# A change to a kernel

A Trainium2 kernel in raw Bass. Each change is traced through the code before it is run; then its result is given, and at the end why.

## The inputs

From the reference program:

~~~python
D_MODEL = 1024
BATCH = 1
SEQ = 128
DEPTH = 1
DEC_BATCH = 1
DEC_SEQ = 2048
PAST_LEN = 256
GRID_W = 64
NA_HEAD_DIM = 64
NA_WIDTH = D_MODEL // 2
NA_HEADS = NA_WIDTH // NA_HEAD_DIM
NA_KH_MAX = 8
NA_KW = 16
NA_QB = 16
NA_KC = min(GRID_W, NA_QB + NA_KW)
HG_DK = 64
HG_DV = 64
HG_WIDTH = D_MODEL // 4
HG_HEADS = HG_WIDTH // HG_DK
HG_CHUNK = 64
POOL_WINDOWS = (2, 4, 8, 16)
POOL_GROUPS = len(POOL_WINDOWS)
POOL_WIDTH = D_MODEL // 4
POOL_GROUP_DIM = POOL_WIDTH // POOL_GROUPS
MIX_WIDTH = NA_WIDTH + HG_WIDTH + POOL_WIDTH
IN_WIDTH = 3 * NA_WIDTH + 5 * HG_WIDTH + POOL_WIDTH
N_EXPERTS = 16
EXPERT_FF = 1024
EC_CAPACITY_FACTOR = 2
CTX_BLOCK = 128
EPS = 1e-6
NEG_BIG = -1e30
kernel_name = 'hybrid_na_hgrn2_pool_ec_diffusion_step'
_drawn_inputs = setup_inputs
def setup_inputs(seed: int = 0) -> dict:
    key = jax.random.key(seed)
    ks = jax.random.split(key, 24)
    D = D_MODEL
    def nrm(k, shape, s=1.0):
        return jax.random.normal(k, shape, jnp.float32) * s
    return {
        'x_prompt': nrm(ks[0], (BATCH, SEQ, D)),
        'x_sample': nrm(ks[1], (DEC_BATCH, DEC_SEQ, D)),
        'cache_na_k': nrm(ks[2], (DEC_BATCH, DEPTH, PAST_LEN, NA_HEADS, NA_HEAD_DIM)),
        'cache_na_v': nrm(ks[3], (DEC_BATCH, DEPTH, PAST_LEN, NA_HEADS, NA_HEAD_DIM)),
        'state_hgrn': nrm(ks[4], (DEC_BATCH, DEPTH, 2, HG_HEADS, HG_DK, HG_DV), 0.5),
        'c': nrm(ks[5], (DEC_BATCH, D)),
        'c_ctx': nrm(ks[6], (D,)),
        'ada_w': nrm(ks[7], (DEPTH, D, 6 * D), 0.5 * D ** -0.5),
        'ada_b': nrm(ks[8], (DEPTH, 6 * D), 0.02),
        'norm_pre_mix': 1.0 + nrm(ks[9], (DEPTH, D), 0.05),
        'norm_post_mix': 1.0 + nrm(ks[10], (DEPTH, D), 0.05),
        'norm_pre_ffn': 1.0 + nrm(ks[11], (DEPTH, D), 0.05),
        'norm_post_ffn': 1.0 + nrm(ks[12], (DEPTH, D), 0.05),
        'w_in': nrm(ks[13], (DEPTH, D, IN_WIDTH), D ** -0.5),
        'w_out': nrm(ks[14], (DEPTH, MIX_WIDTH, D), MIX_WIDTH ** -0.5),
        'na_rpb': nrm(ks[15], (DEPTH, NA_HEADS, 2 * NA_KH_MAX - 1, 2 * NA_KW - 1), 0.5),
        'hg_lb': nrm(ks[16], (DEPTH, 2, HG_WIDTH), 0.5),
        'hg_norm': 1.0 + nrm(ks[17], (DEPTH, HG_WIDTH), 0.05),
        'pool_w': nrm(ks[18], (DEPTH, POOL_GROUPS, POOL_GROUP_DIM, POOL_GROUP_DIM), POOL_GROUP_DIM ** -0.5),
        'pool_scale': 1.0 + nrm(ks[19], (DEPTH, POOL_WIDTH), 0.05),
        'w_router': nrm(ks[20], (DEPTH, D, N_EXPERTS), D ** -0.5),
        'w_gate': nrm(ks[21], (DEPTH, N_EXPERTS, D, EXPERT_FF), D ** -0.5),
        'w_up': nrm(ks[22], (DEPTH, N_EXPERTS, D, EXPERT_FF), D ** -0.5),
        'w_down': nrm(ks[23], (DEPTH, N_EXPERTS, EXPERT_FF, D), EXPERT_FF ** -0.5),
    }
def setup_inputs(seed=0):
    import zlib
    import numpy as np
    out = dict(_drawn_inputs(seed))
    spreads = {}
    factors = {'state_hgrn': 34.782, 'norm_post_ffn': 4.116, 'hg_norm': 2.873}
    for name, (base, spread) in spreads.items():
        noise = np.random.default_rng([zlib.crc32(name.encode()), seed]).standard_normal(out[name].shape)
        drawn = base * np.exp(spread * noise) if base else spread * noise
        out[name] = __import__('jax').numpy.asarray(drawn.astype(out[name].dtype))
    for name, factor in factors.items():
        out[name] = (out[name] * factor).astype(out[name].dtype)
    return out
~~~

## The kernel

This version passes the check below. Parts that the changes do not touch are left out, as marked.

~~~python
import numpy as np
import concourse.bass as bass
from concourse import mybir
from contextlib import ExitStack
F32 = mybir.dt.float32
F32R = mybir.dt.float32r
BF16 = mybir.dt.bfloat16
I32 = mybir.dt.int32
ALU = mybir.AluOpType
ACT = mybir.ActivationFunctionType
AX = mybir.AxisListType
P = 128
D = 1024
KD = D // P
N_LAT, N_CTX = 2048, 128
TILES = (N_LAT + N_CTX) // P
LAT_TILES = N_LAT // P
CTX_TILE = LAT_TILES
N_TOK = TILES * P
PAST = 256
HD = 64
NA_W, HG_W, POOL_W = 512, 256, 256
# ... lines 23 to 25 left out
E_N, FF = 16, 1024
CAP_LAT, CAP_CTX = 2 * N_LAT // E_N, 2 * N_CTX // E_N
NEG_BIG = -1e30
LAT, CTX = 0, 1
GRID_W, Q_COLS, K_COLS, SKEW_ROWS = 64, 16, 32, 23
# ... lines 31 to 45 left out
    def sb(self, name, shape, dt=F32):
        return self.stack.enter_context(self.nc.sbuf_tensor(name, shape, dt))
    def ps(self, name, shape=(P, 512), dt=F32):
        return self.stack.enter_context(self.nc.psum_tensor(name, list(shape), dt))
    def sem(self, name):
        self.sems.append(self.nc.alloc_semaphore(name))
        return self.sems[-1]
# ... lines 53 to 57 left out
            def _(pool):
                nc.gpsimd.memset(g.ident[:, :], 0.0).then_inc(s_fill, 1)
                nc.gpsimd.memset(g.ones[:, :], 1.0)
                nc.gpsimd.memset(g.eps[:, :], EPS)
                pool.wait_ge(s_fill, 1)
                nc.gpsimd.affine_select(out=g.ident[:, :], in_=g.ident[:, :], compare_op=ALU.not_equal, fill=1.0,
                                        base=0, pattern=[[-1, P]], channel_multiplier=1)
HG_MASKS = 12
POOL_MASKS = 24
MASKS = 2 * HG_MASKS + POOL_MASKS
# ... lines 68 to 70 left out
    sums, after, keep = hg_masks(masks, rev)
    def keep_if(ap, base, cm, pattern):
        link(nc.gpsimd.affine_select(out=ap, in_=ap, compare_op=ALU.is_ge, fill=0.0, base=base,
                                     pattern=pattern, channel_multiplier=cm))
# ... lines 75 to 84 left out
        S = P >> l
# ... lines 86 to 118 left out
    _, prev, nxt = pool_masks(masks)
    def keep_if(ap, base, cm, step):
        link(nc.gpsimd.affine_select(out=ap, in_=ap, compare_op=ALU.is_ge, fill=0.0, base=base,
                                     pattern=[[step, P]], channel_multiplier=cm))
# ... lines 123 to 136 left out
    cur, _, _ = pool_masks(masks)
# ... lines 138 to 144 left out
    link(nc.vector.scalar_tensor_tensor(out=cnt[:, 3, :], in0=cnt[:, 1, :], scalar=float(-w), in1=cnt[:, 2, :],
                                        op0=ALU.add, op1=ALU.add))
# ... lines 147 to 153 left out
def trunk_in(nc, g, a, out, gates, masks_d, q_d, k_d, v_d, hgp, pads, bias_q, bias_k, v_w):
# ... lines 155 to 161 left out
    LOADS, PLACES, H = 3, 3 * KD // 2, KD // 2
# ... lines 163 to 173 left out
        rest = held[:, MASKS * P:]
        band = rest[:, 0:4 * P].rearrange("p (n t) -> p n t", t=P)
        cnt = rest[:, 4 * P:8 * P].rearrange("p (n t) -> p n t", t=P)
# ... lines 177 to 198 left out
        ps = [m.ps(f"hp_ps{i}") for i in range(4)]
# ... lines 200 to 210 left out
        s_w = [m.sem(f"hp_w{i}") for i in range(LOADS)]
# ... lines 212 to 214 left out
        s_flip, s_low, s_ck, s_tab, s_vw = (m.sem("hp_" + x) for x in ("flip", "low", "ck", "tab", "vw"))
# ... lines 216 to 303 left out
        def high(k):
            return ex[:, k % 2, 0:columns(stores[k][0])].bitcast(F32R)
        def low(k):
            return res[:, k % 2, :, :].rearrange("p s c -> p (s c)")[:, 0:columns(stores[k][0])].bitcast(F32R)
# ... lines 308 to 417 left out
                def link(ins):
                    n[0] += 1
                    ins.then_inc(s_pc, 1)
                    pool.wait_ge(s_pc, n[0])
# ... lines 422 to 711 left out
                def link(ins):
                    k[0] += 1
                    ins.then_inc(s_dc, 1)
                    dve.wait_ge(s_dc, k[0])
# ... lines 716 to 817 left out
def hg_pass(nc, g, a, out, hgp, masks_d, rev, o_fwd):
    with Mem(nc) as m:
        hm = m.sb(f"hg_masks{rev}", [P, HG_MASKS, P])
        sums32, after32, keep = hg_masks(hm, rev)
        sums, after = m.sb(f"hg_sums{rev}", [P, 6, P], F32R), m.sb(f"hg_after{rev}", [P, P], F32R)
        order = [CTX_TILE] + (list(range(LAT_TILES))[::-1] if rev else list(range(LAT_TILES)))
        T, NS = len(order), 2 * len(order)
        R = 6
        NEAR, FAR = 2 * P, slice(2 * P, 3 * P)
        slot_lf = 3 if rev else 1
        rows = m.sb(f"hg_rows{rev}", [P, R, 5, HG_W])
# ... lines 829 to 839 left out
        S = [m.sb(f"hg_S{i}{rev}", [P, 2, P]) for i in range(2)]
# ... lines 841 to 845 left out
        pT, pX2, pO, pU = (m.ps(f"hg_p{x}{rev}") for x in ("T", "X2", "O", "U"))
        pA = m.ps(f"hg_pA{rev}", (P, 2, 512))
        pX1 = [m.ps(f"hg_pX1{i}{rev}") for i in range(2)]
        sem = lambda x: m.sem(f"hg_{x}_{rev}")
        s_in = [sem(f"in{i}") for i in range(R)]
        s_init, s_s0, s_masks, s_mr, s_zero = map(sem, ("init", "s0", "masks", "mr", "zero"))
        s_lh, s_ll, s_tr, s_qk, s_x1, s_x2, s_e2, s_exp = map(sem, ("lh", "ll", "tr", "qk", "x1", "x2", "e2", "exp"))
        s_w, s_k, s_a, s_am, s_as, s_o, s_u, s_st, s_oev = map(sem, ("w", "k", "a", "am", "as", "o", "u", "st", "oev"))
# ... lines 854 to 1156 left out
    first = KEY_ROWS * gk
# ... lines 1158 to 1162 left out
def attention(nc, g, a, out, bias_q, bias_k, q_d, k_d, v_d, v_w, sums_d):
    with Mem(nc) as m:
# ... lines 1165 to 1170 left out
        R = 8
        PT = m.sb("at_P", [P, R, 512])
        FQ = m.sb("at_bias_q", [P, 2, 2048])
# ... lines 1174 to 1184 left out
        MX = m.ps("at_MX", (P, 2, 512))
        SB = [m.ps(f"at_SB{i}") for i in range(3)]
        O = [m.ps(f"at_O{i}") for i in range(2)]
        PM = m.ps("at_PM")
        sem = lambda x: m.sem("at_" + x)
# ... lines 1190 to 1192 left out
        s_so = [sem(f"so{i}") for i in range(2)]
        s_log = sem("log")
        s_new, s_one, s_c, s_d, s_cap = map(sem, ("new", "one", "c", "d", "cap"))
# ... lines 1196 to 1247 left out
        def rows_of(h):
            return slice(HD * (h % 2), HD * (h % 2) + HD)
# ... lines 1250 to 1254 left out
        with nc.Block() as block:
# ... lines 1256 to 1342 left out
            def _(pool):
                n = [0]
                def link(ins):
                    n[0] += 1
                    ins.then_inc(s_c, 1)
                    pool.wait_ge(s_c, n[0])
# ... lines 1349 to 1352 left out
                nc.gpsimd.iota(fi[:, :], [[1, K_COLS]], base=0, channel_multiplier=0,
                               allow_small_or_imprecise_dtypes=True).then_inc(s_cap, 1)
# ... lines 1355 to 1408 left out
                def scale(u):
# ... lines 1410 to 1412 left out
                    if u % 5 < J_N:
                        grid = g.mixA[r, h // 2, 0:N_LAT].rearrange("p (r c) -> p r c", c=GRID_W)
                        dst = grid[:, :, Q_COLS * (u % 5):Q_COLS * (u % 5) + Q_COLS]
# ... lines 1416 to 1508 left out
            def _(act):
                def exps(z):
# ... lines 1511 to 1513 left out
                    if is_local(z):
                        act.wait_ge(s_bias, N_LOCAL[z + 1])
                        src = PT[:, z % R, 0:w]
                    else:
                        act.wait_ge(s_st, z + 1)
                        src = SB[z % 3][:, 0:w]
# ... lines 1520 to 1553 left out
            def _(dve):
                n = [0]
                def link(ins):
                    n[0] += 1
                    ins.then_inc(s_d, 1)
                    dve.wait_ge(s_d, n[0])
# ... lines 1560 to 1591 left out
                def block_max(u, i):
# ... lines 1593 to 1596 left out
                    if j == J_N:
                        src, dst, bias = MX[:, 0, 0:P], junk[:, 0, 0:P], FQ[:, 0, 384:384 + P]
                    else:
# ... lines 1600 to 1602 left out
                        src, dst = MX[:, :, 0:w], junk[:, :, 0:w]
# ... lines 1604 to 1627 left out
def mix_and_project(nc, g, a, gates, masks_d, hgp, x1_d, xn_d):
# ... lines 1629 to 1631 left out
    with Mem(nc) as m:
# ... lines 1633 to 1651 left out
        Y = [m.ps(f"op_Y{i}", (P, 2, 512)) for i in range(2)]
        T0, T1 = m.ps("op_T0"), m.ps("op_T1")
        pp, py = m.ps("po_pp", (P, 2, 256)), m.ps("po_py")
        sem = lambda x: m.sem("op_" + x)
        s_w, s_g, s_x, s_mh = sem("w"), sem("g"), [sem("x0"), sem("x1")], sem("mh")
        s_wo, s_wh, s_wl, s_mixh, s_ml = [sem("wo0"), sem("wo1")], sem("wh"), sem("wl"), sem("mix_high"), sem("mix_low")
        s_y, s_q1, s_r1, s_t1, s_x1, s_q2, s_r2, s_xn, s_c = map(sem, ("y", "q1", "r1", "t1", "x1d", "q2", "r2", "xn", "c"))
        s_T, s_ea, s_ed, s_lg, s_mx, s_ex, s_ri, s_af = map(sem, ("T", "ea", "ed", "lg", "mx", "ex", "ri", "af"))
# ... lines 1660 to 1667 left out
        with nc.Block() as block:
# ... lines 1669 to 1717 left out
            def _(pool):
                nc.gpsimd.memset(pw[:, :, :], 0.0).then_inc(s_wz, 1)
                nc.gpsimd.memset(mh[:, :], -0.5).then_inc(s_mh, 1)
                pool.wait_ge(s_mh, 1)
                k = 0
                for t in range(TILES):
                    for i, (done, ready) in enumerate(((s_q1, s_r1), (s_q2, s_r2))):
                        v = st[:, t % 2, i:i + 1]
                        pool.wait_ge(done, t + 1)
                        nc.gpsimd.tensor_scalar(v, v, 1.0 / D, EPS, ALU.mult, ALU.add).then_inc(s_c, 1)
                        k += 1
                        pool.wait_ge(s_c, k)
                        nc.gpsimd.tensor_tensor(v, v, mh[:, :], ALU.pow).then_inc(ready, 1)
            @block.tensor
            def _(pe):
                def means(t):
# ... lines 1734 to 1740 left out
                    for pr in range(2):
# ... lines 1742 to 1751 left out
                        for i, (rows, mat) in enumerate(terms):
                            last = nc.tensor.matmul(pp[:, pr, :].rearrange("p (w t) -> p w t", w=2), rows, mat, start=(i == 0), stop=(i == len(terms) - 1),
                                                    skip_group_check=True)
# ... lines 1755 to 1882 left out
            def _(dve):
# ... lines 1884 to 1951 left out
                for t in range(TILES + 1):
# ... lines 1953 to 1960 left out
                    if t < TILES:
                        normed(t)
                    if t + 5 < LAT_TILES:
# ... lines 1964 to 1973 stand in the diff
        spread, over = m.sb("ch_spread", [P, 3, P]), m.sb("ch_over", [P, 3 * P], BF16)
        same, alike = m.sb("ch_same", [P, E_N]), m.sb("ch_alike", [P, 2, 8, E_N], F32R)
        part, wide = m.sb("ch_part", [P, 2, 2], F32R), m.sb("ch_wide", [P, 2, P])
# ... lines 1977 to 2014 stand in the diff
                    nc.tensor.transpose(pt[:, i * P:(i + 1) * P], g.aff[:, 8 * i:8 * i + 8, :].rearrange("p t e -> p (t e)"), g.ident[:, :])
                nc.tensor.transpose(pt[0:E_N, 2 * P:3 * P], g.aff[:, CTX_TILE, :], g.ident[:, :]).then_inc(s_sp, 1)
                for r in range(BITS):
                    for i in range(2):
                        pe.wait_ge(s_m, 2 * r + i + 1)
                        last = nc.tensor.matmul(pc[:, 2 * i:2 * i + 2], alike[:, i].rearrange("p t e -> p (t e)"), part[:, i, :],
                                                start=True, stop=True, skip_group_check=True)
                    last.then_inc(s_cnt, 1)
                pe.wait_ge(s_wide, 1)
# ... lines 2024 to 2027 left out
                for t in range(LAT_TILES):
                    nc.tensor.matmul(pc[:, 0:E_N], one[:, :], mask[:, t, :], start=(t == 0), stop=(t == LAT_TILES - 1),
                                     skip_group_check=True)
                nc.tensor.matmul(pc[:, E_N:2 * E_N], one[:, :], mask[:, CTX_TILE, :], start=True,
                                 stop=True, skip_group_check=True).then_inc(s_cnt, 1)
                for r, x in enumerate((eq, chosen)):
                    pe.wait_ge(s_m, 2 * BITS + 2 + r)
                    nc.tensor.matmul(pp[:, 0:ALL], before[:, :], x[:, :, :].rearrange("p t e -> p (t e)"), start=True, stop=False,
                                     skip_group_check=True)
                    for d in range(1, LAT_TILES):
# ... lines 2038 to 2053 stand in the diff
                def link(ins):
                    k[0] += 1
# ... lines 2056 to 2063 stand in the diff
                    return x[:, 0:E_N].unsqueeze(1).to_broadcast([P, LAT_TILES, E_N])
                def count(i):
                    f, (n, c) = cand[:, :].bitcast(F32), ((P, slice(0, 2 * P)), (E_N, slice(2 * P, 3 * P)))[i]
                    v = spread[0:n].rearrange("p i t -> p (i t)")[:, c]
                    nc.vector.tensor_scalar(over[0:n, c], v, f[0:n, i:i + 1], 0.0, ALU.is_ge, ALU.add,
                                            accum_out=part[0:n, i, 0:1]).then_inc(s_m, 1)
# ... lines 2070 to 2089 left out
                compare(mask, thr, ALU.is_gt).then_inc(s_m, 1)
                compare(eq, thr, ALU.is_equal).then_inc(s_m, 1)
                dve.wait_ge(s_cnt, BITS + 1)
                nc.vector.tensor_scalar(need[:, 0:E_N], pc[:, 0:E_N], -1.0, float(CAP_LAT), ALU.mult, ALU.add)
                link(nc.vector.tensor_scalar(need[:, E_N:], pc[:, E_N:2 * E_N], -1.0, float(CAP_CTX), ALU.mult, ALU.add))
                dve.wait_ge(s_pre, 1)
                ppv = pp[:, 0:ALL].rearrange("p (t e) -> p t e", e=E_N)
                nc.vector.tensor_tensor(t0[:, 0:LAT_TILES, :], ppv[:, 0:LAT_TILES, :], per_expert(need), ALU.is_lt)
# ... lines 2098 to 2139 stand in the diff
    CHUNKS = 6
    CW = 2 * P
    LOADS, SPLITS = 3, 4
    AHEAD = SPLITS - 1
    UNITS = 2 * CHUNKS
    GROUPS = ((0, P), (P, P), (2 * P, CAP_CTX))
# ... lines 2146 to 2152 stand in the diff
        hs = m.sb("ex_hs", [P, 2, CAP])
# ... lines 2154 to 2223 stand in the diff
                    nc.gpsimd.tensor_copy(sel_out[0:CAP_CTX, 2:3], g.rows[0:CAP_CTX, 2:3, e]).then_inc(s_so, 1)
                    pool.wait_ge(s_so, e + 1)
                    for b in range(2):
                        pool.wait_ge(s_re[b], 3 * e + 3)
                    for i in range(3):
                        n = P if i < 2 else CAP_CTX
                        src = YR[:, i, :] if i < 2 else YC[:, :]
                        pool.indirect_dma_start(ff_d, bass.IndirectOffsetOnAxis(ap=sel_out[0:n, i:i + 1], axis=0), src, None,
                                                compute_op=ALU.add).then_inc(s_sc, 16)
                for e in range(E_N):
                    body(e, e == 0, e == E_N - 1)
                pool.wait_ge(s_sc, 48 * E_N)
# ... lines 2236 to 2240 left out
            def _(pe):
                def inputs(e, first, blocks=range(KD)):
                    pe.wait_ge(s_g, 48 * e + 48)
                    for k in blocks:
                        b = k % 2
                        if k >= 2:
                            pe.wait_ge(s_xe[b], (KD // 2) * e + k // 2)
                        elif not first:
# ... lines 2249 to 2255 stand in the diff
                    for b in range(2):
                        if i == 0:
                            pe.wait_ge(s_ye[b], (DB // 2) * e + DB // 2)
# ... lines 2259 to 2264 left out
                def body(e, first, last):
# ... lines 2266 to 2268 left out
                    for f in range(FB):
                        pe.wait_ge(s_low, UNITS * e + f + 1)
                        _, high, low = unit(f)
                        if f >= 2 or not first:
                            pe.wait_ge(s_h, FB * e + f - 1)
                        for i, ps in enumerate((G, U)):
                            for k in range(KD):
                                mm = product(ps[f % 2][:, 0:CAP], high[:, i, k, :], low[:, i, k, :], xsH[:, k, :], xsL[:, k, :],
                                             k == 0, k == KD - 1)
# ... lines 2278 to 2286 stand in the diff
                        _, high, low = unit(FB + d // 2)
                        c = slice((d % 2) * P, (d % 2 + 1) * P)
                        if d >= 2:
# ... lines 2290 to 2296 stand in the diff
                        if not last and d < KD // 2 - 1:
                            inputs(e + 1, first, (2 * d + 2, 2 * d + 3))
                    if last:
                        for i in range(3):
                            outputs(e, i, KD // 2)
                over_experts(pe, body)
            def rows(e, i, b):
                n = P if i < 2 else CAP_CTX
                dst = YR[:, i, b * 512:(b + 1) * 512] if i < 2 else YC[:, b * 512:(b + 1) * 512]
                return dst, T[b][0:n, :], g.gatev[0:n, i, e:e + 1] if isinstance(e, int) else g.gatev[0:n, i, bass.ds(e, 1)]
            @block.scalar
            def _(act):
# ... lines 2309 to 2320 left out
                def outputs(e, i):
# ... lines 2322 to 2324 left out
                    dst, src, gate = rows(e, i, 0)
                    nc.scalar.activation(dst, src, ACT.Copy, scale=gate).then_inc(s_re[0], 1)
                def high(e, u, first, last):
                    if u >= UNITS:
                        if last:
                            return
                        e, u, first = e + 1, u - UNITS, False
                    q = u // 2
                    act.wait_ge(s_w[q % LOADS], 64 * e + 32 * (q // LOADS) + 32)
                    if u >= SPLITS:
                        act.wait_ge(s_gu, FB * e + u - SPLITS + 1)
                    elif not first:
                        act.wait_ge(s_dn, DB * e - DB + 2 * u + 2)
                    v, h, _ = unit(u)
# ... lines 2339 to 2346 stand in the diff
                        act.wait_ge(s_gu, FB * e + f + 1)
                        if f >= 2 or not first:
                            act.wait_ge(s_h, FB * e + f - 1)
                        nc.scalar.activation(sil[:, f % 2, :], G[f % 2][:, 0:CAP], ACT.Silu).then_inc(s_sil, 1)
# ... lines 2351 to 2367 left out
            def _(dve):
# ... lines 2369 to 2382 left out
                def outputs(e, i):
                    dve.wait_ge(s_ty, 6 * e + 2 * i + 2)
                    if i == 0 and not (isinstance(e, int) and e == 0):
                        dve.wait_ge(s_sc, 48 * e)
                    dst, src, gate = rows(e, i, 1)
                    nc.vector.tensor_scalar(dst, src, gate, None, ALU.mult).then_inc(s_re[1], 1)
                def low(e, u, last):
                    if u >= UNITS and last:
                        return
                    dve.wait_ge(s_high, UNITS * e + u + 1)
                    v, h, l = unit(u % UNITS)
# ... lines 2394 to 2401 stand in the diff
                        dve.wait_ge(s_sil, FB * e + f + 1)
                        if f == 0 and not first:
                            dve.wait_ge(s_dn, DB * e)
                        nc.vector.tensor_tensor(hs[:, f % 2, :], sil[:, f % 2, :], U[f % 2][:, 0:CAP], ALU.mult).then_inc(s_hv, 1)
                        dve.wait_ge(s_hv, FB * e + f + 1)
                        nc.vector.tensor_copy(hsH[:, f, :], hs[:, f % 2, :]).then_inc(s_hh, 1)
                        dve.wait_ge(s_hh, FB * e + f + 1)
# ... lines 2409 to 2414 stand in the diff
                        if d % 2 == 0:
                            low(e, FB + AHEAD + d // 2, last)
                        else:
# ... lines 2418 to 2420 left out
                            nc.vector.tensor_copy(yT[:, d, :], Y[1][:, 0:CAP]).then_inc(s_ye[1], 1)
# ... lines 2422 to 2427 left out
def finish(nc, g, gates, x1_d, ff_d, out):
    R = 4
    with Mem(nc) as m:
# ... lines 2431 to 2435 left out
        sem = lambda x: m.sem("fi_" + x)
        s_g, s_mh, s_q, s_c, s_r, s_t, s_y = map(sem, ("g", "mh", "q", "c", "r", "t", "y"))
# ... lines 2438 to 2442 left out
            def _(sp):
                sp.dma_start(G2[:, :, :], gates[1].partition_broadcast(P)).then_inc(s_g, 16)
                for t in range(TILES):
                    if t >= R:
                        sp.wait_ge(s_y, t - R + 1)
                    sp.dma_start(ff[:, t % R, :], ff_d[t * P:(t + 1) * P, :]).then_inc(s_in[t % R], 16)
                    sp.dma_start(x1[:, t % R, :], x1_d[t * P:(t + 1) * P, :]).then_inc(s_in[t % R], 16)
            @block.gpsimd
            def _(pool):
                nc.gpsimd.memset(mh[:, :], -0.5).then_inc(s_mh, 1)
                pool.wait_ge(s_mh, 1)
                for t in range(TILES):
                    v = st[:, t:t + 1]
                    pool.wait_ge(s_q, t + 1)
                    nc.gpsimd.tensor_scalar(v, v, 1.0 / D, EPS, ALU.mult, ALU.add).then_inc(s_c, 1)
                    pool.wait_ge(s_c, t + 1)
                    nc.gpsimd.tensor_tensor(v, v, mh[:, :], ALU.pow).then_inc(s_r, 1)
            @block.scalar
            def _(act):
                for t in range(TILES + 1):
                    if t < TILES:
                        act.wait_ge(s_in[t % R], 32 * (t // R + 1))
                        if t >= 1:
                            act.wait_ge(s_q, t)
                        nc.scalar.activation(sq[:, :], ff[:, t % R, :], ACT.Square, accum_out=st[:, t:t + 1]).then_inc(s_q, 1)
                    if t >= 1:
                        act.wait_ge(s_y, t)
                        act.dma_start(y_rows(t - 1), y[:, (t - 1) % R, :]).then_inc(s_o[(t - 1) % R], 16)
                for b in range(R):
                    act.wait_ge(s_o[b], 16 * ((TILES + R - 1 - b) // R))
            @block.vector
            def _(dve):
                dve.wait_ge(s_g, 16)
                for t in range(TILES):
                    b = t % R
                    dve.wait_ge(s_r, t + 1)
                    if t >= R:
                        dve.wait_ge(s_o[b], 16 * (t // R))
                    nc.vector.scalar_tensor_tensor(out=y[:, b, :], in0=ff[:, b, :], scalar=st[:, t:t + 1],
                                                   in1=G2[:, LAT if t < LAT_TILES else CTX, :], op0=ALU.mult, op1=ALU.mult).then_inc(s_t, 1)
                    dve.wait_ge(s_t, t + 1)
                    nc.vector.tensor_tensor(y[:, b, :], y[:, b, :], x1[:, b, :], ALU.add).then_inc(s_y, 1)
class Globals:
    pass
def program(nc, a, out):
    dram = lambda name, shape: nc.dram_tensor(name, shape, F32, kind="Internal").ap()
# ... lines 2489 to 2498 left out
    xn_d = dram("xn_rows", [N_TOK, D])
    ff_d = dram("ff_rows", [N_TOK, D])
    with Mem(nc) as m:
        g = Globals()
        g.ident = m.sb("ident", [P, P])
# ... lines 2504 to 2509 left out
        g.aff = m.sb("affinities", [P, TILES, E_N])
        g.rows = m.sb("chosen_rows", [P, 3, E_N], I32)
        g.gatev = m.sb("chosen_gates", [P, 3, E_N])
        with Mem(nc) as mm:
            g.mixA = mm.sb("mix_attention", [P, 4, N_TOK])
            attention(nc, g, a, out, bias_q, bias_k, q_d, k_d, v_d, v_w, sums_d)
            g.mixB = mm.sb("mix_rest", [P, 2, N_TOK])
            with Mem(nc) as mo:
                o_fwd = mo.sb("o_fwd", [P, TILES, HG_W])
# ... lines 2519 to 2525 stand in the diff
        'norm_pre_mix', 'norm_post_mix', 'norm_pre_ffn', 'norm_post_ffn', 'w_in', 'w_out', 'na_rpb',
        'hg_lb', 'hg_norm', 'pool_w', 'pool_scale', 'w_router', 'w_gate', 'w_up', 'w_down']
_OUTS = [('y_prompt', (1, N_CTX, D)), ('y_sample', (1, N_LAT, D)), ('nk', (1, 1, N_CTX, 8, HD)),
# ... lines 2529 to 2545 left out
~~~

## The check

Each version is built for the chip and then run in the instruction-level simulator with its race detector on. The run must end, and the outputs must be finite and agree with the reference within bounds. A version can fail by a data race, a semaphore race, a deadlock, NaN or inf, wrong values, a read of memory that it has not written, or a refusal by the build. The simulator fills memory that was never written with NaN and refuses most reads of bytes that still belong to an earlier tile.

## Change 1, to the kernel above

~~~diff
--- before.py
+++ after.py
@@ -1964,10 +1964,50 @@
                         row_low(t + 5)
                     if t >= 1:
                         soft(t - 1)
-def choose(nc, g, ff_d):
+class Lists:
+    pass
+def list_state(m):
+    L = Lists()
+    L.NP = 5
+    L.place, L.spot = m.sb("li_place", [P, TILES, E_N]), m.sb("li_spot", [P, TILES, E_N])
+    L.pay = m.sb("li_pay", [P, TILES, E_N, L.NP], BF16)
+    L.slot, L.OH = m.sb("li_slot", [P, P], BF16), m.sb("li_OH", [P, TILES, P], BF16)
+    L.halves, L.got = m.sb("li_halves", [P, TILES, 2, L.NP], BF16), m.sb("li_got", [P, 3, L.NP])
+    L.s_oh, L.s_l, L.s_got, L.s_le = (m.sem("li_" + x) for x in ("oh", "l", "got", "le"))
+    return L
+def of_expert(x, n):
+    return x[:, :, n:n + 1] if isinstance(n, int) else x[:, :, bass.ds(n, 1)]
+def list_marks(nc, dve, L, n):
+    if not (isinstance(n, int) and n == 0):
+        dve.wait_ge(L.s_l, n)
+    nc.vector.tensor_tensor(L.OH[:, :, :], L.slot[:, :].unsqueeze(1).to_broadcast([P, TILES, P]),
+                            of_expert(L.spot, n).to_broadcast([P, TILES, P]), ALU.is_equal)
+    pay = L.pay[:, :, n:n + 1, :] if isinstance(n, int) else L.pay[:, :, bass.ds(n, 1), :]
+    pay = pay.rearrange("p t e n -> p t (e n)")
+    for h, op in ((0, ALU.is_lt), (1, ALU.is_ge)):
+        last = nc.vector.scalar_tensor_tensor(out=L.halves[:, :, h, :], in0=of_expert(L.place, n).to_broadcast([P, TILES, L.NP]),
+                                              scalar=P + 0.5, in1=pay, op0=op, op1=ALU.mult)
+    last.then_inc(L.s_oh, 1)
+def list_products(nc, pe, L, pl, n):
+    pe.wait_ge(L.s_oh, n + 1)
+    if not (isinstance(n, int) and n == 0):
+        pe.wait_ge(L.s_got, n)
+    for t in range(LAT_TILES):
+        nc.tensor.matmul(pl[:, 0:2 * L.NP], L.OH[:, t, :], L.halves[:, t, :, :].rearrange("p h n -> p (h n)"),
+                         start=(t == 0), stop=(t == LAT_TILES - 1), skip_group_check=True)
+    nc.tensor.matmul(pl[:, 2 * L.NP:3 * L.NP], L.OH[:, CTX_TILE, :], L.halves[:, CTX_TILE, 0, :],
+                     start=True, stop=True, skip_group_check=True).then_inc(L.s_l, 1)
+def list_decode(nc, dve, g, L, pl, n):
+    dve.wait_ge(L.s_l, n + 1)
+    nc.vector.tensor_copy(L.got[:, :, :], pl[:, 0:3 * L.NP].rearrange("p (h n) -> p h n", n=L.NP)).then_inc(L.s_got, 1)
+    dve.wait_ge(L.s_got, n + 1)
+    nc.vector.scalar_tensor_tensor(out=of_expert(g.rows, n), in0=L.got[:, :, 1:2], scalar=float(P), in1=L.got[:, :, 0:1],
+                                   op0=ALU.mult, op1=ALU.add)
+    nc.vector.tensor_reduce(of_expert(g.gatev, n), L.got[:, :, 2:L.NP], AX.X, ALU.add).then_inc(L.s_le, 1)
+def choose(nc, g, ff_d, L, zero, s_clear, load, high, low, gather):
     LE, ALL = LAT_TILES * E_N, TILES * E_N
     BITS = 30
-    NP = 5
+    NP = L.NP
     with Mem(nc) as m:
         thr = m.sb("ch_thr", [P, 2 * E_N])
         cand, cut = m.sb("ch_cand", [P, 2], I32), m.sb("ch_cut", [P, 2], I32)
@@ -1977,38 +2017,40 @@
         one, before = m.sb("ch_one", [P, P], BF16), m.sb("ch_before", [P, P], BF16)
         mask, eq, chosen = (m.sb("ch_" + x, [P, TILES, E_N], BF16) for x in ("mask", "eq", "chosen"))
         need = m.sb("ch_need", [P, 2 * E_N])
-        t0, place = m.sb("ch_t0", [P, TILES, E_N]), m.sb("ch_place", [P, TILES, E_N])
-        slot = m.sb("ch_slot", [P, P], BF16)
-        OH = m.sb("ch_OH", [P, 2, TILES, P], BF16)
-        pay = m.sb("ch_pay", [P, TILES, E_N, NP], BF16)
-        halves = m.sb("ch_halves", [P, TILES, E_N, 2 * NP], BF16)
-        lists = m.sb("ch_lists", [P, 3, E_N, NP])
-        rowf = m.sb("ch_rowf", [P, 3, E_N])
-        pc, pp, pt = m.ps("ch_pc"), m.ps("ch_pp"), m.ps("ch_pt")
-        pl = [m.ps(f"ch_pl{i}") for i in range(2)]
+        t0, rest = m.sb("ch_t0", [P, TILES, E_N]), m.sb("ch_rest", [P, TILES, E_N])
+        pc, pp, pt, pl = m.ps("ch_pc"), m.ps("ch_pp"), m.ps("ch_pt"), m.ps("ch_pl")
         sem = lambda x: m.sem("ch_" + x)
-        s_k, s_cst, s_m, s_cnt, s_d, s_pre, s_oh, s_l, s_le = map(sem, ("k", "cst", "m", "cnt", "d", "pre", "oh", "l", "le"))
-        s_sp, s_wide, s_back = map(sem, ("sp", "wide", "back"))
-        zero = m.sb("ch_zero", [P, D])
-        s_z, s_zo = sem("z"), sem("zo")
+        s_k, s_cst, s_m, s_cnt, s_d, s_pre, s_sp, s_wide, s_back, s_pay, s_zo = map(
+            sem, ("k", "cst", "m", "cnt", "d", "pre", "sp", "wide", "back", "pay", "zo"))
         with nc.Block() as block:
             @block.sync
             def _(sp):
-                sp.wait_ge(s_z, 1)
+                load(sp)
+                sp.wait_ge(s_clear, 1)
                 sp.dma_start(ff_d.rearrange("(t p) d -> p t d", p=P), zero[:, :].unsqueeze(1).to_broadcast([P, TILES, D])).then_inc(s_zo, 16)
                 sp.wait_ge(s_zo, 16)
             @block.gpsimd
             def _(pool):
-                nc.gpsimd.memset(zero[:, :], 0.0).then_inc(s_z, 1)
+                nc.gpsimd.memset(zero[:, :], 0.0).then_inc(s_clear, 1)
                 nc.gpsimd.memset(one[:, :], 1.0)
                 nc.gpsimd.memset(before[:, :], 1.0).then_inc(s_k, 1)
-                nc.gpsimd.iota(slot[:, :], [[1, P]], base=0, channel_multiplier=0, allow_small_or_imprecise_dtypes=True)
-                nc.gpsimd.iota(pay[:, :, :, 0:1], [[0, ALL]], base=0, channel_multiplier=1, allow_small_or_imprecise_dtypes=True)
-                nc.gpsimd.iota(pay[:, :, :, 1:2], [[1, TILES], [0, E_N]], base=0, channel_multiplier=0,
+                nc.gpsimd.iota(L.slot[:, :], [[1, P]], base=1, channel_multiplier=0, allow_small_or_imprecise_dtypes=True)
+                nc.gpsimd.iota(L.pay[:, :, :, 0:1], [[0, ALL]], base=0, channel_multiplier=1, allow_small_or_imprecise_dtypes=True)
+                nc.gpsimd.iota(L.pay[:, :, :, 1:2], [[1, TILES], [0, E_N]], base=0, channel_multiplier=0,
                                allow_small_or_imprecise_dtypes=True).then_inc(s_k, 1)
                 pool.wait_ge(s_k, 2)
                 nc.gpsimd.affine_select(out=before[:, :], in_=before[:, :], compare_op=ALU.is_ge, fill=0.0, base=-1,
                                         pattern=[[1, P]], channel_multiplier=-1).then_inc(s_cst, 1)
+                nc.gpsimd.tensor_copy(L.pay[:, :, :, 2], g.aff[:, :, :]).then_inc(s_pay, 1)
+                pool.wait_ge(s_pay, 1)
+                nc.gpsimd.tensor_tensor(rest[:, :, :], g.aff[:, :, :], L.pay[:, :, :, 2], ALU.subtract).then_inc(s_pay, 1)
+                pool.wait_ge(s_pay, 2)
+                nc.gpsimd.tensor_copy(L.pay[:, :, :, 3], rest[:, :, :]).then_inc(s_pay, 1)
+                pool.wait_ge(s_pay, 3)
+                nc.gpsimd.tensor_tensor(L.pay[:, :, :, 4], rest[:, :, :], L.pay[:, :, :, 3], ALU.subtract).then_inc(s_pay, 1)
+                pool.wait_ge(L.s_le, 1)
+                pool.wait_ge(s_zo, 16)
+                gather(pool)
             @block.tensor
             def _(pe):
                 for i in range(2):
@@ -2038,16 +2080,12 @@
                         last = nc.tensor.matmul(pp[:, d * E_N:LE], one[:, :], x[:, 0:LAT_TILES - d, :].rearrange("p t e -> p (t e)"),
                                                 start=False, stop=(d == LAT_TILES - 1), skip_group_check=True)
                     last.then_inc(s_pre, 1)
-                for e in range(E_N):
-                    pe.wait_ge(s_oh, e + 1)
-                    if e >= 2:
-                        pe.wait_ge(s_le, e - 1)
-                    o = OH[:, e % 2]
-                    for t in range(LAT_TILES):
-                        nc.tensor.matmul(pl[e % 2][:, 0:2 * NP], o[:, t, :], halves[:, t, e, :],
-                                         start=(t == 0), stop=(t == LAT_TILES - 1), skip_group_check=True)
-                    nc.tensor.matmul(pl[e % 2][0:CAP_CTX, 2 * NP:3 * NP], o[:, CTX_TILE, 0:CAP_CTX], pay[:, CTX_TILE, e, :],
-                                     start=True, stop=True, skip_group_check=True).then_inc(s_l, 1)
+                for n in range(2):
+                    list_products(nc, pe, L, pl, n)
+            @block.scalar
+            def _(act):
+                for u in range(3):
+                    high(act, u)
             @block.vector
             def _(dve):
                 k = [0]
@@ -2056,8 +2094,7 @@
                     ins.then_inc(s_d, 1)
                     dve.wait_ge(s_d, k[0])
                 aff_l, aff_c = g.aff[:, 0:LAT_TILES, :], g.aff[:, CTX_TILE, :]
-                def compare(dst, thresholds, op):
-                    f = thresholds[:, :]
+                def compare(dst, f, op):
                     nc.vector.tensor_tensor(dst[:, 0:LAT_TILES, :], aff_l, f[:, 0:E_N].unsqueeze(1).to_broadcast([P, LAT_TILES, E_N]), op)
                     return nc.vector.tensor_tensor(dst[:, CTX_TILE, :], aff_c, f[:, E_N:2 * E_N], op)
                 def per_expert(x):
@@ -2098,42 +2135,19 @@
                 link(nc.vector.tensor_tensor(t0[:, CTX_TILE, :], ppv[:, CTX_TILE, :], need[:, E_N:], ALU.is_lt))
                 link(nc.vector.tensor_tensor(t0[:, :, :], t0[:, :, :], eq[:, :, :], ALU.mult))
                 nc.vector.tensor_tensor(chosen[:, :, :], t0[:, :, :], mask[:, :, :], ALU.add).then_inc(s_m, 1)
-                link(nc.vector.tensor_copy(pay[:, :, :, 2], g.aff[:, :, :]))
-                link(nc.vector.tensor_tensor(place[:, :, :], g.aff[:, :, :], pay[:, :, :, 2], ALU.subtract))
-                link(nc.vector.tensor_copy(pay[:, :, :, 3], place[:, :, :]))
-                link(nc.vector.tensor_tensor(pay[:, :, :, 4], place[:, :, :], pay[:, :, :, 3], ALU.subtract))
+                dve.wait_ge(s_m, 2 * BITS + 3)
                 dve.wait_ge(s_pre, 2)
-                link(nc.vector.scalar_tensor_tensor(out=place[:, :, :], in0=ppv, scalar=1.0, in1=chosen[:, :, :], op0=ALU.add, op1=ALU.mult))
-                link(nc.vector.tensor_scalar(place[:, :, :], place[:, :, :], -1.0, None, ALU.add))
-                over_cap = place[:, :, :].unsqueeze(3).to_broadcast([P, TILES, E_N, NP])
-                for h, op in ((0, ALU.is_lt), (1, ALU.is_ge)):
-                    nc.vector.scalar_tensor_tensor(out=halves[:, :, :, h * NP:(h + 1) * NP], in0=over_cap, scalar=P - 0.5, in1=pay[:, :, :, :],
-                                                   op0=op, op1=ALU.mult)
-                link(nc.vector.tensor_scalar(t0[:, :, :], place[:, :, :], P - 0.5, -float(P), ALU.is_ge, ALU.mult))
-                link(nc.vector.tensor_tensor(place[:, :, :], place[:, :, :], t0[:, :, :], ALU.add))
-                def decode(e):
-                    dve.wait_ge(s_l, e + 1)
-                    pv = pl[e % 2]
-                    nc.vector.tensor_copy(lists[:, 0:2, e, :], pv[:, 0:2 * NP].rearrange("p (h n) -> p h n", n=NP))
-                    nc.vector.tensor_copy(lists[0:CAP_CTX, 2, e, :], pv[0:CAP_CTX, 2 * NP:3 * NP]).then_inc(s_le, 1)
-                for e in range(E_N):
-                    if e >= 2:
-                        dve.wait_ge(s_l, e - 1)
-                    for t in range(LAT_TILES):
-                        nc.vector.tensor_scalar(OH[:, e % 2, t, :], slot[:, :], place[:, t, e:e + 1], None, ALU.is_equal)
-                    nc.vector.tensor_scalar(OH[:, e % 2, CTX_TILE, 0:CAP_CTX], slot[:, 0:CAP_CTX], place[:, CTX_TILE, e:e + 1], None,
-                                            ALU.is_equal).then_inc(s_oh, 1)
-                    if e >= 1:
-                        decode(e - 1)
-                decode(E_N - 1)
-                dve.wait_ge(s_le, E_N)
-                for h, n in ((slice(0, 2), P), (slice(2, 3), CAP_CTX)):
-                    l = lists[0:n, h]
-                    link(nc.vector.scalar_tensor_tensor(out=rowf[0:n, h], in0=l[:, :, :, 1], scalar=float(P), in1=l[:, :, :, 0],
-                                                        op0=ALU.mult, op1=ALU.add))
-                    link(nc.vector.tensor_copy(g.rows[0:n, h], rowf[0:n, h]))
-                    link(nc.vector.tensor_tensor(g.gatev[0:n, h], l[:, :, :, 2], l[:, :, :, 3], ALU.add))
-                    link(nc.vector.tensor_tensor(g.gatev[0:n, h], g.gatev[0:n, h], l[:, :, :, 4], ALU.add))
+                link(nc.vector.scalar_tensor_tensor(out=L.place[:, :, :], in0=ppv, scalar=1.0, in1=chosen[:, :, :], op0=ALU.add, op1=ALU.mult))
+                link(nc.vector.tensor_scalar(t0[:, :, :], L.place[:, :, :], P + 0.5, -float(P), ALU.is_ge, ALU.mult))
+                link(nc.vector.tensor_tensor(L.spot[:, :, :], L.place[:, :, :], t0[:, :, :], ALU.add))
+                dve.wait_ge(s_pay, 4)
+                list_marks(nc, dve, L, 0)
+                low(dve, 0)
+                list_decode(nc, dve, g, L, pl, 0)
+                list_marks(nc, dve, L, 1)
+                low(dve, 1)
+                list_decode(nc, dve, g, L, pl, 1)
+                low(dve, 2)
 def experts(nc, g, a, xn_d, ff_d):
     CAP = CAP_LAT + CAP_CTX
     FB, DB = FF // P, D // P
@@ -2146,7 +2160,51 @@
     with Mem(nc) as m:
         W = m.sb("ex_w", [P, LOADS, 4 * KD * P])
         WH, WL = m.sb("ex_whigh", [P, SPLITS, 2 * KD * P], F32R), m.sb("ex_wlow", [P, SPLITS, 2 * KD * P], F32R)
-        XG, XC = m.sb("ex_XG", [P, 2, D]), m.sb("ex_XC", [CAP_CTX, D])
+        XG, XC = m.sb("ex_XG", [P, 2, D]), m.sb("ex_XC", [P, D])
+        sel_in, sel_out = m.sb("ex_sel_in", [P, 3], I32), m.sb("ex_sel_out", [P, 3], I32)
+        L = list_state(m)
+        sem = lambda x: m.sem("ex_" + x)
+        s_w = [sem(f"w{i}") for i in range(LOADS)]
+        s_high, s_low, s_si, s_g, s_zero = map(sem, ("high", "low", "si", "g", "zero"))
+        def unit(u):
+            w, parts = W[:, u // 2 % LOADS, :], (WH[:, u % SPLITS, :], WL[:, u % SPLITS, :])
+            if u < FB:
+                return (w.rearrange("p (i k c) -> p i k c", i=2, c=CW)[:, :, :, (u % 2) * P:(u % 2 + 1) * P],
+                        *(x.rearrange("p (i k c) -> p i k c", i=2, c=P) for x in parts))
+            return (w.rearrange("p (f c) -> p f c", c=2 * CW)[:, :, (u % 2) * CW:(u % 2 + 1) * CW],
+                    *(x.rearrange("p (f c) -> p f c", c=CW) for x in parts))
+        def load(sp, e, q):
+            rows_of = lambda w: a[w][0, e].rearrange("(k p) n -> p k n", p=P)
+            for i in range(2):
+                if q < CHUNKS - 2:
+                    dst = W[:, q % LOADS, :].rearrange("p (i k c) -> p i k c", i=2, c=CW)[:, i]
+                    src = rows_of(("w_gate", "w_up")[i])[:, :, q * CW:(q + 1) * CW]
+                else:
+                    h = slice(i * FB // 2, (i + 1) * FB // 2)
+                    c = (q - CHUNKS + 2) * 2 * CW
+                    dst = W[:, q % LOADS, :].rearrange("p (f c) -> p f c", c=2 * CW)[:, h]
+                    src = rows_of("w_down")[:, h, c:c + 2 * CW]
+                sp.dma_start(dst, src).then_inc(s_w[q % LOADS], 16)
+        def first_loads(sp):
+            for q in range(LOADS):
+                load(sp, 0, q)
+        def first_high(act, u):
+            act.wait_ge(s_w[u // 2], 32)
+            v, h, _ = unit(u)
+            nc.scalar.activation(h, v, ACT.Copy).then_inc(s_high, 1)
+        def first_low(dve, u):
+            dve.wait_ge(s_high, u + 1)
+            v, h, l = unit(u)
+            nc.vector.tensor_tensor(l, v, h, ALU.subtract).then_inc(s_low, 1)
+        def gather(pool, e):
+            nc.gpsimd.tensor_copy(sel_in[:, 0:2], g.rows[:, 0:2, e])
+            nc.gpsimd.tensor_copy(sel_in[0:CAP_CTX, 2:3], g.rows[0:CAP_CTX, 2:3, e]).then_inc(s_si, 1)
+            pool.wait_ge(s_si, e + 1)
+            for i in range(3):
+                n = P if i < 2 else CAP_CTX
+                dst = XG[:, i, :] if i < 2 else XC[0:CAP_CTX, :]
+                pool.indirect_dma_start(dst, None, xn_d, bass.IndirectOffsetOnAxis(ap=sel_in[0:n, i:i + 1], axis=0)).then_inc(s_g, 16)
+        choose(nc, g, ff_d, L, XC, s_zero, first_loads, first_high, first_low, lambda pool: gather(pool, 0))
         xs = m.sb("ex_xs", [P, 4, CAP])
         xsH, xsL = m.sb("ex_xs_high", [P, KD, CAP], F32R), m.sb("ex_xs_low", [P, KD, CAP], F32R)
         sil = m.sb("ex_silu", [P, 2, CAP])
@@ -2154,70 +2212,44 @@
         hsH, hsL = m.sb("ex_hs_high", [P, FB, CAP], F32R), m.sb("ex_hs_low", [P, FB, CAP], F32R)
         yT = m.sb("ex_yT", [P, DB, CAP])
         YR, YC = m.sb("ex_YR", [P, 2, D]), m.sb("ex_YC", [CAP_CTX, D])
-        sel_in, sel_out = m.sb("ex_sel_in", [P, 3], I32), m.sb("ex_sel_out", [P, 3], I32)
         G = [m.ps(f"ex_G{i}") for i in range(2)]
         U = [m.ps(f"ex_U{i}") for i in range(2)]
         Y = [m.ps(f"ex_Y{i}") for i in range(2)]
         T = [m.ps(f"ex_T{i}") for i in range(2)]
-        sem = lambda x: m.sem("ex_" + x)
-        s_w = [sem(f"w{i}") for i in range(LOADS)]
-        s_high, s_low, s_xl, s_hv, s_hh = sem("high"), sem("low"), sem("xl"), sem("hv"), sem("hh")
+        pl = Y[0][:, CAP:CAP + 3 * L.NP]
+        s_xl, s_hv, s_hh = sem("xl"), sem("hv"), sem("hh")
         s_gu, s_sil, s_h, s_tx, s_dn, s_ty = map(sem, ("gu", "sil", "h", "tx", "dn", "ty"))
         s_xe = [sem("xe0"), sem("xe1")]
         s_ye = [sem("ye0"), sem("ye1")]
         s_re = [sem("re0"), sem("re1")]
-        s_si, s_so, s_g, s_sc = sem("si"), sem("so"), sem("g"), sem("sc")
+        s_so, s_sc = sem("so"), sem("sc")
         def over_experts(eng, body):
             body(0, True, False)
             body(1, False, False)
-            with eng.Fori(2, E_N - 1) as e:
+            with eng.Fori(2, E_N - 2) as e:
                 body(e, False, False)
+            body(E_N - 2, False, False)
             body(E_N - 1, False, True)
-        def unit(u):
-            w, parts = W[:, u // 2 % LOADS, :], (WH[:, u % SPLITS, :], WL[:, u % SPLITS, :])
-            if u < FB:
-                return (w.rearrange("p (i k c) -> p i k c", i=2, c=CW)[:, :, :, (u % 2) * P:(u % 2 + 1) * P],
-                        *(x.rearrange("p (i k c) -> p i k c", i=2, c=P) for x in parts))
-            return (w.rearrange("p (f c) -> p f c", c=2 * CW)[:, :, (u % 2) * CW:(u % 2 + 1) * CW],
-                    *(x.rearrange("p (f c) -> p f c", c=CW) for x in parts))
+        def lists_left(e):
+            return not isinstance(e, int) or e + 2 < E_N
         with nc.Block() as block:
             @block.sync
             def _(sp):
                 def body(e, first, last):
-                    rows_of = lambda w: a[w][0, e].rearrange("(k p) n -> p k n", p=P)
-                    for q in range(CHUNKS):
+                    for q in range(LOADS if first else 0, CHUNKS):
                         if q >= LOADS:
                             sp.wait_ge(s_low, UNITS * e + 2 * (q - LOADS) + 2)
-                        elif not first:
+                        else:
                             sp.wait_ge(s_low, UNITS * e - UNITS + 2 * (q + LOADS) + 2)
-                        for i in range(2):
-                            if q < CHUNKS - 2:
-                                dst = W[:, q % LOADS, :].rearrange("p (i k c) -> p i k c", i=2, c=CW)[:, i]
-                                src = rows_of(("w_gate", "w_up")[i])[:, :, q * CW:(q + 1) * CW]
-                            else:
-                                h = slice(i * FB // 2, (i + 1) * FB // 2)
-                                c = (q - CHUNKS + 2) * 2 * CW
-                                dst = W[:, q % LOADS, :].rearrange("p (f c) -> p f c", c=2 * CW)[:, h]
-                                src = rows_of("w_down")[:, h, c:c + 2 * CW]
-                            sp.dma_start(dst, src).then_inc(s_w[q % LOADS], 16)
+                        load(sp, e, q)
                 over_experts(sp, body)
             @block.gpsimd
             def _(pool):
-                def gather(e, first):
-                    if not first:
-                        pool.wait_ge(s_tx, KD * e)
-                    nc.gpsimd.tensor_copy(sel_in[:, 0:2], g.rows[:, 0:2, e])
-                    nc.gpsimd.tensor_copy(sel_in[0:CAP_CTX, 2:3], g.rows[0:CAP_CTX, 2:3, e]).then_inc(s_si, 1)
-                    pool.wait_ge(s_si, e + 1)
-                    for i in range(3):
-                        n = P if i < 2 else CAP_CTX
-                        dst = XG[:, i, :] if i < 2 else XC[:, :]
-                        pool.indirect_dma_start(dst, None, xn_d, bass.IndirectOffsetOnAxis(ap=sel_in[0:n, i:i + 1], axis=0)).then_inc(s_g, 16)
                 def body(e, first, last):
-                    if first:
-                        gather(0, True)
                     if not last:
-                        gather(e + 1, False)
+                        pool.wait_ge(s_tx, KD * e + KD)
+                        pool.wait_ge(L.s_le, e + 2)
+                        gather(pool, e + 1)
                     if not first:
                         pool.wait_ge(s_sc, 48 * e)
                     nc.gpsimd.tensor_copy(sel_out[:, 0:2], g.rows[:, 0:2, e])
@@ -2249,7 +2281,7 @@
                             pe.wait_ge(s_re[b], 3 * e - 3)
                         for i, (c, n) in enumerate(GROUPS):
                             src = XG[:, i, k * P:(k + 1) * P] if i < 2 else XC[:, k * P:(k + 1) * P]
-                            last = nc.tensor.transpose(T[b][:, c:c + n], src, g.ident[0:n, 0:n])
+                            last = nc.tensor.transpose(T[b][:, c:c + P], src, g.ident[:, :])
                         last.then_inc(s_tx, 1)
                 def outputs(e, i, inputs_out):
                     c, n = GROUPS[i]
@@ -2278,9 +2310,10 @@
                         mm.then_inc(s_gu, 1)
                         if not first and f < 3:
                             outputs(e - 1, f, KD)
+                        if f == 5 and lists_left(e):
+                            list_products(nc, pe, L, pl, e + 2)
                     if not last:
                         inputs(e + 1, first, (0, 1))
-                    pe.wait_ge(s_h, FB * e + FB)
                     for d in range(DB):
                         if d % 2 == 0:
                             pe.wait_ge(s_low, UNITS * e + FB + d // 2 + 1)
@@ -2290,7 +2323,11 @@
                             pe.wait_ge(s_ye[d % 2], (DB // 2) * e + d // 2)
                         elif not first:
                             pe.wait_ge(s_ye[d % 2], (DB // 2) * e)
+                        if d == 0 and lists_left(e):
+                            pe.wait_ge(L.s_got, e + 3)
                         for f in range(FB):
+                            if d == 0:
+                                pe.wait_ge(s_h, FB * e + f + 1)
                             mm = product(Y[d % 2][:, 0:CAP], high[:, f, c], low[:, f, c], hsH[:, f, :], hsL[:, f, :],
                                          f == 0, f == FB - 1)
                         mm.then_inc(s_dn, 1)
@@ -2339,8 +2376,6 @@
                     nc.scalar.activation(h, v, ACT.Copy).then_inc(s_high, 1)
                 def body(e, first, last):
                     if first:
-                        for u in range(AHEAD):
-                            high(0, u, True, False)
                         inputs(0, True)
                     for f in range(FB):
                         high(e, f + AHEAD, first, last)
@@ -2394,8 +2429,6 @@
                     nc.vector.tensor_tensor(l, v, h, ALU.subtract).then_inc(s_low, 1)
                 def body(e, first, last):
                     if first:
-                        for u in range(AHEAD):
-                            low(0, u, False)
                         inputs(0, True)
                     for f in range(FB):
                         low(e, f + AHEAD, last)
@@ -2409,6 +2442,10 @@
                         nc.vector.tensor_tensor(hsL[:, f, :], hs[:, f % 2, :], hsH[:, f, :], ALU.subtract).then_inc(s_h, 1)
                         if not first and f < 3:
                             outputs(e - 1, f)
+                        if f == 3 and lists_left(e):
+                            list_marks(nc, dve, L, e + 2)
+                        if f == 6 and lists_left(e):
+                            list_decode(nc, dve, g, L, pl, e + 2)
                     if not last:
                         inputs(e + 1, False, (0, 1))
                     for d in range(DB):
@@ -2519,7 +2556,6 @@
                 hg_pass(nc, g, a, out, hgp, masks_d, 0, o_fwd)
                 hg_pass(nc, g, a, out, hgp, masks_d, 1, o_fwd)
             mix_and_project(nc, g, a, gates, masks_d, hgp, x1_d, xn_d)
-        choose(nc, g, ff_d)
         experts(nc, g, a, xn_d, ff_d)
         finish(nc, g, gates, x1_d, ff_d, out)
 _INS = ['x_prompt', 'x_sample', 'cache_na_k', 'cache_na_v', 'state_hgrn', 'c', 'c_ctx', 'ada_w', 'ada_b',
~~~

### Trace

1. Hunks in order.
- New list helpers. `list_state` makes `place`, `spot`, `pay`, `slot`, `OH`, `halves`, `got` and semaphores `oh`, `l`, `got`, `le`. `list_marks` (DVE), `list_products` (PE) and `list_decode` (DVE) handle one expert.
- `choose`: takes `L`, XC as `zero`, and callbacks. It has PSUM `pc, pp, pt, pl`, SP loads weights, Pool builds `pay` and gathers expert 0, PE and DVE do lists 0 and 1, ACT does three highs.
- `compare` takes `f` directly. The DVE tail is rewritten with 1-based places.
- `experts`: XC becomes [P, D]; `unit`, `load` and `gather` move up; `choose` is called inside; `pl` is `Y[0][:, CAP:CAP+15]`; Fori ends at 14.
- SP starts at q=3 for the first expert. Pool gathers behind `s_tx` and `L.s_le`. XC transposes use 128 rows.
- PE: products at f==5, an `s_got` wait at d==0, and `s_h` waits per f. ACT and DVE lose the AHEAD prologue. DVE gets marks at f==3 and decode at f==6.
- `program` drops its own `choose` call.

2. Are the slot numbers right with `base=1`? `place = (ppv+1)*chosen` is 1..256 for a chosen token and 0 otherwise. t0 = -128 where place >= 128.5, so `spot` is 1..128, or 0 when unchosen. Slots are 1..128, exact in bf16, so an unchosen token matches no column. Place 128 goes to half 0, spot 128; place 129 goes to half 1, spot 1. Half 0 keeps `pay` for unchosen tokens (0 < 128.5), but their OH row is zero. Context places are 1..16, half 0. The old -1 shift and the new base agree.

3. Is `chosen` read safely by DVE? `s_m` counts 60 from the rounds, 61 mask, 62 eq, 63 chosen; the new `dve.wait_ge(s_m, 2 * BITS + 3)` waits for 63, and PE's r=1 also waits for 63. Each write of `L.place`, `t0`, `L.spot` is linked before the next read.

4. Who writes `pay` and `slot` before `list_marks(0)`? Pool iotas end with `s_k`=2, which Pool waits on; the four residual steps raise `s_pay` 1..4 with waits between. DVE waits `s_pay` 4, which covers iotas and columns 2 to 4. `rest` is separate from `place`, so Pool and DVE share no scratch.

5. The list handshake, n=0: marks raise `s_oh`=1; PE writes `pl`, `s_l`=1; DVE copies, `s_got`=1, waits for it, writes rows and gates, `s_le`=1. n=1: marks wait `s_l`>=1 before overwriting OH and halves; PE waits `s_oh`>=2 and `s_got`>=1 before overwriting `pl`. The inc sits on the last of three in-order DVE instructions, and ScalarE/VectorE queues are strict FIFO as the Trainium skill's TensorE page states, so OH is finished too.

6. Operands. OH and halves are both bf16; products are [128,128] by [128,10] or [128,5] into fp32 PSUM. `p t e n -> p t (e n)` merges a size-1 axis. `of_expert` outputs are [P,3,1], and the reduce input is [P,3,3]. Rows are `128*tile + p`, whole numbers up to 2175, exact in fp32 when written to int32. Context partitions 16..127 decode to zero and are not used by the gather, which takes `sel_in[0:16, 2:3]`.

7. XC as the zero source: could the gather overwrite it while the zero DMA reads? Pool runs `pool.wait_ge(s_zo, 16)` before `gather(pool)`. The zero DMA waits `s_clear`. XC rows 16..127 stay zero afterwards, because each gather writes `XC[0:CAP_CTX, :]`. The transpose of all 128 rows therefore reads written bytes, and its output `T[b][:, 256:384]` stays inside the 512-column bank.

8. Gather 0 also needs the list: `L.s_le`>=1 covers rows and gates of expert 0. DVE's decode(1) writes elements n=1 while Pool reads n=0: interleaved, disjoint addresses. `s_g` reaches 48, as the PE wait `48 * e + 48` at e=0 needs. XG, XC and `sel_in` belong to the outer Mem, so leaving `choose`'s Mem does not free them.

9. Weights. SP loads q=0..2 in `choose`, each slot's semaphore reaching 32; `first_high` u=0,1 waits s_w[0], u=2 waits s_w[1]. `s_high` and `s_low` end at 3. The body starts at u=f+3=3, waiting `s_high`>=4, so the removed prologue is exactly replaced. SP continues at q=3 waiting `s_low`>=2 (slot 0 read as units 0, 1); expert 1, q=0 waits 12*1-12+8=8. Sums stay 64 per slot per expert.

10. The shared bank: does `pl` in Y[0] collide? CAP=272, so columns 272..286. At f==5 of body e>=1, PE has passed `outputs(e-1, 0)`, whose `s_ye[b]` wait is 4(e-1)+4=4e, all evacuations of the previous expert. For e=0 the bank is unused. DVE's reader at f==6 waits `s_l`; the next PE write to Y[0] at d==0 waits `L.s_got`>=e+3, the copy of list e+2. ACT reads Y[0] only after that. `start=True` clears bits when no Y[0] sum is open, so the zero region costs nothing.

11. Can f==5 lock? PE's f=5 waits `s_h` 8e+4, raised by DVE at f=3; marks follow immediately and wait only for `s_l` e+2, already reached by list e+1. DVE f=4, 5 need `s_sil` from G units already issued. PE then issues the products, f=6 and 7; DVE f=6 waits for sil 7, then decodes with `s_l` e+3 raised. ACT `high` waits on `s_gu` at most f, behind PE. No cycle.

12. The removed `s_h` 8e+8 wait: at d==0, f, PE waits 8e+f+1 before reading hsH/hsL[:, f]; by f=7 all eight hold, so d>=1 is covered. The overwrite side keeps `s_dn` 8e.

13. The loop ends: Fori e=2..13 makes lists 4..15; body 0 and 1 made 2 and 3; bodies 14 and 15 have `e + 2 < 16` false, on PE and DVE alike. Pool at e=14 waits `s_le`>=16, which body 13 reaches. Pool at e waits `s_tx` 8e+8, the same number as the old `KD * (e+1)`, which protects XG, XC and `sel_in`. Gates for e are read by ACT and DVE in body e+1, three bodies after decode; PE and DVE counters passed since then order them.

14. Space. W 49152, WH and WL 65536, XG and XC 12288, lists about 9.9 KB, later tensors 64512: about 201.4 KB against about 212,800 bytes usable. Visible globals add about 2 to 3 KB. Lines 2504 to 2509 are left out, so the total is not closed, but some 9 KB appear free.

15. Dynamic slices: `bass.ds(n, 1)` with n=e+2 on DVE resembles `g.gatev[..., bass.ds(e, 1)]` already in use. The `rearrange` after it changes no offset. Nothing printed blocks it.

16. Weighing: no fault was followed to a failure. The riskiest new access is the list product in Y[0]'s bank, closed by the `s_ye` wait in `outputs` before it and by `pe.wait_ge(L.s_got, e + 3)` after it. Remaining doubt lies in unseen globals and in Mem's exit after the gathers and loads are issued. The forecast is that the version should pass.

Verdict before the run: it passes the check (chance of passing: 82 in 100).

### Result

The version passed the check.

## Why change 1 passed

A near version failed with a data race:

~~~text
PsumBankConflict: PSUM bank conflict (core 0): PE WRITE(ex_Y0) and the earlier DVE READ(ex_Y0) both use PSUM bank 4, partitions 0-31, and nothing orders them: the earlier instruction is DVE instruction #2520 and engine PE is only synchronized with DVE instructions through #2515.
Prior Instruction I-26136 : DVE TensorCopy wait:S[li_l]>=3 out=[dt.float32@li_got_set:[[15, 128], [1, 15]]] in=[dt.float32@ex_Y0_set+272:[[512, 128], [1, 15]]]  update:S[li_got]++1
[cut]
~~~

From that version to this one:

~~~diff
--- before.py
+++ after.py
@@ -2324,4 +2324,6 @@
                         elif not first:
                             pe.wait_ge(s_ye[d % 2], (DB // 2) * e)
+                        if d == 0 and lists_left(e):
+                            pe.wait_ge(L.s_got, e + 3)
                         for f in range(FB):
                             if d == 0:
~~~

The change puts the list sums in a bank that the down projection also uses: `pl = Y[0][:, CAP:CAP + 3 * L.NP]`, columns 272 to 286. The next writer of that bank is the product into `Y[0]` at d==0. DVE reads the sums in `list_decode` at f==6, after the seventh `s_h` increment of the body and before the eighth. The old `pe.wait_ge(s_h, FB * e + FB)` would have covered that read, but the change takes it out. The new waits are `pe.wait_ge(s_h, FB * e + f + 1)`. Products f=0 to 6 need at most seven increments, so none of them follows the decode. `pe.wait_ge(L.s_got, e + 3)` orders it, because `s_got` rises with the copy itself.

The near version differs only in that wait. Its message names the DVE copy from `ex_Y0_set+272`, with `li_l` at 3, so n=2 and e=0. The PE write is likely the first down product of expert 0. Its columns 0 to 271 do not overlap the sums. The rule of one bank and partitions 0-31 comes from the message, and the Trainium skill's PSUM page gives the same one by bank × quadrant, whatever the columns.

On a chip. No chip run of this version is shown, and a pass in the simulator leaves that open.

The trace in hindsight. The forecast was right. Step 10 decided it: it named the shared bank and the `s_got` wait that the near version lacks. Step 12 followed the removed `s_h` wait only for `hsH` and `hsL`. It missed that this wait would also have ordered the decode.

Step 13 is false where it says gates are read "in body e+1, three bodies after decode" for every e. Lists 0 and 1 are decoded in `choose`. For expert 15, PE issues the outputs under `if last:` in body 15, two bodies after the decode in body 13.

Step 11, "waits on `s_gu` at most f", is false at f=0 for e>=1: there u=3 takes the `s_dn` wait, 8e.

The pass settles, for the simulator, the space sum of step 14 and the Mem exit of step 16. Steps 10 and 14 leaned on left-out lines for the reader of `Y[0]` and the globals.

To carry over. When a change places a small result in spare columns of a PSUM bank and also splits or removes a wait, find the last read of those columns and check that the bank's next PE write waits for it. Disjoint columns do not help.
